# A change to a kernel

A Trainium2 kernel in raw Bass. Each change is traced through the code before it is run; then its result is given, and at the end why.

## The inputs

From the reference program:

~~~python
D_MODEL = 1024
BATCH = 1
SEQ = 1024
DEPTH = 1
CHUNK = 64
D_MIX = D_MODEL
SB_HEADS = 8
SB_HEAD_DIM = 64
D_SB = SB_HEADS * SB_HEAD_DIM
CONV_GROUPS = 8
D_CONV = D_MIX - D_SB
CONV_WIDTH = 3
Q_BLOCK = 128
D_IN_PROJ = 3 * D_SB + 3 * D_CONV
PEER_HEADS = 8
N_KEYS = 128
N_EXPERTS = N_KEYS * N_KEYS
D_KEY = 256
D_HALF = D_KEY // 2
TOPK_HALF = 16
TOPK = 16
TOKEN_BLOCK = 128
EPS = 1e-6
kernel_name = "hymba_stickbreak_shortconv_peer_block"
_drawn_inputs = setup_inputs
def setup_inputs(seed: int = 0) -> dict:
    key = jax.random.key(seed)
    ks = jax.random.split(key, 16)
    f32 = jnp.float32
    def gain(k, n):
        return (1.0 + 0.02 * jax.random.normal(k, (DEPTH, n))).astype(f32)
    return {
        "x": jax.random.normal(ks[0], (BATCH, SEQ, D_MODEL), f32),
        "norm1_g": gain(ks[1], D_MODEL),
        "w_in": jax.random.normal(ks[2], (DEPTH, D_MODEL, D_IN_PROJ), f32) * D_MODEL ** -0.5,
        "q_norm_g": gain(ks[3], SB_HEAD_DIM),
        "k_norm_g": gain(ks[4], SB_HEAD_DIM),
        "conv_w": jax.random.normal(ks[5], (DEPTH, CONV_WIDTH, D_CONV), f32) * CONV_WIDTH ** -0.5,
        "sb_out_g": gain(ks[6], D_SB),
        "conv_out_g": gain(ks[7], D_CONV),
        "w_out": jax.random.normal(ks[8], (DEPTH, D_MIX, D_MODEL), f32) * D_MIX ** -0.5,
        "norm2_g": gain(ks[9], D_MODEL),
        "peer_w_q": jax.random.normal(ks[10], (DEPTH, D_MODEL, PEER_HEADS * D_KEY), f32) * D_MODEL ** -0.5,
        "peer_sub_keys": jax.random.normal(ks[11], (DEPTH, 2, N_KEYS, D_HALF), f32) * D_HALF ** -0.5,
        "peer_u": jax.random.normal(ks[12], (DEPTH, N_EXPERTS, D_MODEL), f32) * D_MODEL ** -0.5,
        "peer_v": jax.random.normal(ks[13], (DEPTH, N_EXPERTS, D_MODEL), f32) * 0.5,
    }
def setup_inputs(seed=0):
    import zlib
    import numpy as np
    out = dict(_drawn_inputs(seed))
    spreads = {}
    factors = {'q_norm_g': 11.161,
     'k_norm_g': 15.521,
     'conv_out_g': 2.81,
     'sb_out_g': 5.178,
     'norm2_g': 3.55}
    for name, (base, spread) in spreads.items():
        noise = np.random.default_rng([zlib.crc32(name.encode()), seed]).standard_normal(out[name].shape)
        drawn = base * np.exp(spread * noise) if base else spread * noise
        out[name] = __import__('jax').numpy.asarray(drawn.astype(out[name].dtype))
    for name, factor in factors.items():
        out[name] = (out[name] * factor).astype(out[name].dtype)
    return out
~~~

## The kernel

This version passes the check below. Parts that the changes do not touch are left out, as marked.

~~~python
from contextlib import ExitStack
import concourse.bass as bass
from concourse import mybir
F32 = mybir.dt.float32
U32 = mybir.dt.uint32
I32 = mybir.dt.int32
ALU = mybir.AluOpType
ACT = mybir.ActivationFunctionType
AX_X = mybir.AxisListType.X
P = 128
D = 1024
S = 1024
BLOCKS = S // P
KD = D // P
HEADS = 8
DH = 64
DSB = HEADS * DH
CH = DSB // P
SCALE = DH ** -0.5
PH = 8
TOPK = 16
NKEYS = 128
PICKS = PH * TOPK
HALF = P // 2
PAIRS = PICKS // 2
QUARTERS = 4
QPICKS = PICKS // QUARTERS
SLOTS = 8
U_HOLD, V_HOLD = 5, SLOTS
TURN = U_HOLD + V_HOLD
CELLS = TURN + 1
W_SLOTS = 3
X_SLOTS = 3
H_SLOTS = 2
G_SLOTS = 4
S_SLOTS = 7
MIX_LAG = 3
PIECES = 48
HELD = 11
EARLY = 32
SPARE = 5
TURN_OVER = SPARE + W_SLOTS
X_AT = (28, 30)
SPARE_END = 4 * TURN_OVER - W_SLOTS
FIRST_HELD = PIECES - HELD
FIRST_ROOM = FIRST_HELD - 6
LOAD_FROM = 8
WARM = 22
EPS = 1e-6
MASKED = -1e30
TAKEN = -3e38
MAGIC = float(0x5F3759DF)
SUPER = (1, 1, 2, 2, 2)
FIRST = [sum(SUPER[:f]) for f in range(len(SUPER))]
WHEN = [(-1, -1, 10), (8, 66, 84), (72, 224, 262), (262, 470, 514), (521, 732, 775)]
RANK_TIME = [0, 2, 4, 7, 9, 11, 14, 15, 17, 20, 25]
RANK_LEAD = 34
STORE_LATER, LOAD_LATER = 6, 10
X_LATE = 4
H2_AT = {3: 266, 5: 518, 7: 790}
PIECE_K, PIECE_V, PIECE_CONV, PIECE_OUT, PIECE_PEER = 4, 8, 12, 24, 32
EARLY_PICKS, FIRST_GATES, FIRST_PICKS = PIECE_PEER + 5, PIECE_PEER + 8, PIECE_PEER + 10
SOON = TOPK // 2
C_G1, C_CONV, C_GCV, C_GSB, C_GQ, C_GK, C_G2, C_END = 0, 8, 20, 24, 28, 29, 30, 38
def super_of(b):
    return max(f for f in range(len(SUPER)) if FIRST[f] <= b)
def heads_at_once(b):
    return max(1, min(HEADS, S // (P * (b + 1)) // 2 * 2))
def passes(b):
    return HEADS // heads_at_once(b)
PASS0 = [sum(passes(b) for b in range(b0)) for b0 in range(BLOCKS + 1)]
def cell(t):
    return U_HOLD * (t % TURN) % TURN
def home(f, j):
    if j >= FIRST_HELD:
        return "held", j - FIRST_HELD
    if f == 0:
        return ("early", j % CELLS) if j < EARLY else ("stream", 0)
    if f == 1 and j < SPARE_END and j % TURN_OVER < SPARE:
        return "spare", j % TURN_OVER
    if j >= FIRST_ROOM:
        kind, room = divmod(j - FIRST_ROOM, 3)
        if f <= room + 1:
            return ("vals", "keys")[kind], room + 1
    return "stream", 0
STREAM = [(f, j) for f in range(len(SUPER)) for j in range(PIECES) if home(f, j)[0] == "stream"]
PLACED = ([(0, j) for j in range(FIRST_HELD, PIECES)] + [(1, j) for j in range(SPARE)]
          + [(1, j) for j in range(FIRST_ROOM, FIRST_HELD)])
def piece_at(n, j):
    if n == 2 and PIECE_OUT <= j < PIECE_PEER:
        return PIECE_OUT + (0, 1, 4, 5, 2, 3, 6, 7)[j - PIECE_OUT]
    return j
def front_steps(f):
    n, blocks = SUPER[f], range(FIRST[f], FIRST[f] + SUPER[f])
    piece = (2.8, 2.0)[n - 1] * n
    def w(*pieces):
        if n == 1:
            return [(piece, ("w", j)) for j in pieces]
        return [(piece / 2, (half, j)) for j in pieces for half in ("v", "w")]
    def pause(ticks):
        return 0.0, ("pause", ticks)
    main = [(1.0, ("norm", blocks[0]))]
    for b in blocks[1:]:
        main += [pause(X_LATE if b >= X_SLOTS + 2 else 0), (1.0, ("norm", b))]
    main += [pause(1), (6.0, ("root1", blocks[0])), pause(6)]
    main += [(2.0, ("h_scale", b)) for b in blocks] + [pause(2)]
    main += [(3.0, ("h", b)) for b in blocks] + [(3.0, ("hT", b)) for b in blocks] + [pause(4)]
    main += w(*range(PIECE_V)) + [(1.0, ("qk_square", b)) for b in blocks] + w(8)
    main += [(6.0, ("qk_root", blocks[0]))] + w(9, 10) + [(3.0, ("qk_scale", b)) for b in blocks] + w(11)
    conv = []
    for c in range(CH):
        j = PIECE_CONV + 3 * c
        if n == 2 and c == 0:
            conv += w(j, j + 1) + [(3.0, ("qk_turn", blocks[0]))] + w(j + 2)
            conv += [(2.0 * n, ("conv", c)), (3.0, ("qk_turn", blocks[1]))]
        else:
            conv += w(*range(j, j + 3)) + [(2.0 * n, ("conv", c))]
    turns = [(b, p) for b in blocks for p in range(passes(b))]
    if n == 1:
        main += [pause(2), (3.0, ("qk_turn", blocks[0]))]
        attend = []
        for b, p in turns:
            attend += [(4.0, ("scores", b, p)), (6.0, ("stick", b, p)), (3.0, ("turn", b, p)),
                       (2.0, ("values", b, p))]
        attend += [(2.0, ("sb_turn", blocks[0])), (1.0, ("sb_sum", blocks[0])), (4.0, ("root2", blocks[0]))]
        main += conv[:3] + attend[:1] + conv[3:5] + attend[1:2] + conv[5:] + attend[2:3] + [(2.0, ("conv_sum",))]
        rest = attend[3:]
        a = 6 if f else 4
        main += rest[:-a]
        main += w(24) if f == 0 else []
        for step, j in zip(rest[-a:], range(25 if f == 0 else 24, 28)):
            main += [step] + w(j)
        main += rest[len(rest) - a + (4 if f else 3):]
        main += [(1.5, ("add", 1, 0)), (1.5, ("add", 1, 1))]
        main += w(*range(28, 32)) + [(1.5, ("add", 0, 0)), (1.5, ("add", 0, 1))]
    else:
        main += conv[:-3] + [(4.0, ("scores", *turns[0]))] + conv[-3:]
        for s in range(len(turns) + 3):
            if s >= 3:
                b, p = turns[s - 3]
                main += [(2.0, ("values", b, p))]
            if 2 <= s < len(turns) + 2:
                main += [(3.0, ("turn", *turns[s - 2]))]
            if s >= 3 and p == passes(b) - 1:
                main += [(2.0, ("sb_turn", b))]
            if 0 < s < len(turns):
                main += [(4.0, ("scores", *turns[s]))]
            if 1 <= s < len(turns) + 1:
                main += [(6.0, ("stick", *turns[s - 1]))]
            if s == 1:
                main += [(2.0, ("conv_sum",))]
            if s >= 3 and p == passes(b) - 1:
                main += [(1.0, ("sb_sum", b))]
        main += [(4.0, ("root2", blocks[0]))]
        for half in range(2):
            for part in (1, 0):
                j = 24 + 4 * half + 2 * (1 - part)
                main += w(j, j + 1) + [(1.5 * n, ("add", part, half))]
    main += [pause(2 if n == 2 else 0)] + [(4.0, ("x_turn", b)) for b in blocks]
    main += [(2.0 if n == 2 else 0.0, ("g2", blocks[0]))] if f else []
    main += [(1.0, ("h2_square", b)) for b in blocks]
    main += [(4.0, ("h2_root", blocks[0])), (2.0, ("h2", blocks[0]))]
    main += [(0.0, ("h2_copy", blocks[0]))] if f else []
    lag, peers = (1 if f == 0 else 2), []
    for j in range(PIECES - PIECE_PEER + lag):
        if j < PIECES - PIECE_PEER:
            peers += w(PIECE_PEER + j)
        if f == 0 and j % 4 == 0 and j:
            peers.insert(len(peers) - 1, (0.5, ("part", j - lag)))
            peers.insert(len(peers) - 1, (1.0, ("key_scores", j // 4 - 1)))
        elif f == 0 and j == 2:
            peers.insert(len(peers) - 1, (0.5, ("part", j - lag)))
            peers.insert(len(peers) - 1, (0.0, ("key_scores_half",)))
        elif j >= lag:
            peers += [(0.5, ("part", j - lag))]
            if (j - lag) % 4 == 3:
                peers += [(1.0, ("key_scores", (j - lag) // 4))]
    if f:
        split = 1 + max(k for k, (_, step) in enumerate(peers) if step == ("key_scores", 0))
        return main + peers[:split], peers[split:]
    place = {step: 1 + k for k, (_, step) in enumerate(peers)}
    head, e, g, z = (place[step] for step in (("key_scores", 0), ("w", EARLY_PICKS), ("w", FIRST_GATES), ("w", FIRST_PICKS)))
    once = [(1.0, (name, *part)) for name, *part in (
        ("first_rank", 0), ("first_rank", 1), ("first_turn",), ("later_rank",), ("later_sums",), ("gate", 0, 0), ("later_look",),
        ("turn_picks", 0, 0))]
    return (main + peers[:head] + [(0.0, ("h2_copy", 0))] + once[:2] + peers[head:e] + once[2:5] + peers[e:g] + once[5:6]
            + peers[g:z] + once[6:]), peers[z:]
def rank_steps(b, q):
    names = [("rank", 0), ("rank", 1), ("rank", 2), ("combine", 0), ("combine", 1), ("combine", 2), ("gate",),
             ("look_up", 0), ("look_up", 1), ("look_up", 2), ("turn_picks",)]
    return [(1.0, (name, b, q, *part)) for name, *part in names]
VECTOR_RANK = {"rank": 1.9, "combine": 1.9, "look_up": 1.8}
VECTOR_SPARE = 1.2
def vector_load(out):
    busy, over = {}, 0.0
    for tick in range(BLOCKS * PICKS):
        for f, name, *args in out.get(tick, ()):
            n = SUPER[f]
            if name == "stick":
                over += 3.6 * heads_at_once(args[0]) * P * (args[0] + 1) / S
            over += {"root1": 2.4, "hT": 1.4, "qk_root": 2.4 + 1.3 * n, "qk_scale": 1.3, "conv": 1.3 + 0.7 * n, "sb_turn": 0.7,
                     "root2": 2.4, "add": 0.8 * n, "x_turn": 1.4, "h2_root": 2.4, "h2": 2.6}.get(name, 0.0)
        busy[tick] = over
        over = max(0.0, over - VECTOR_SPARE)
    return busy
def timetable():
    out = {}
    for f in range(len(SUPER)):
        a, middle, z = WHEN[f]
        for steps, lo, hi in zip(front_steps(f), (a, middle), (middle, z)):
            pauses = sum(step[1] for _, step in steps if step[0] == "pause") if hi > lo else 0
            total, so_far, paused = sum(length for length, _ in steps), 0.0, 0
            for length, step in steps:
                if step[0] == "pause":
                    paused += step[1] if hi > lo else 0
                    continue
                out.setdefault(lo + paused + int((hi - lo - pauses) * so_far / total), []).append((f, *step))
                so_far += length
    for b, tick in H2_AT.items():
        out.setdefault(tick, []).extend([(super_of(b), name, b) for name in ("g2", "h2", "h2_copy")])
    busy = vector_load(out)
    for r in range(1, BLOCKS * QUARTERS):
        before = -2
        b, q = divmod(r, QUARTERS)
        for (_, step), k in zip(rank_steps(b, q), RANK_TIME):
            start = QPICKS * r - RANK_LEAD
            tick = start + k if start >= 0 else -1 + k * (QPICKS * r - 10) // RANK_TIME[-1]
            if step[0] in VECTOR_RANK and start >= 0:
                soon = max(before + 1, tick)
                tick = min(range(soon, soon + 4), key=lambda at: (round(busy.get(at, 0.0), 1), at))
                busy[tick] = busy.get(tick, 0.0) + VECTOR_RANK[step[0]]
            before = tick = max(before, tick)
            out.setdefault(tick, []).append((super_of(b), *step))
    return out
STEPS = timetable()
TICKS = BLOCKS * PICKS
END = TICKS + 2 + MIX_LAG
def scored(b, q):
    f = super_of(b)
    return 4 * FIRST[f] + q * SUPER[f] + (b - FIRST[f]) + 1
def nth(b, q):
    return QUARTERS * b + q + 1
def score_slot(b, q):
    return 3 + q if b % 2 else q % 3
def score_slot_before(b, q):
    if b % 2:
        return nth(b - 2, q) if b > 1 else 0
    if q == 3:
        return nth(b, 0)
    return nth(b - 2, 3 if q == 0 else q) if b else 0
def build(nc, x, wstream, chan, keys, table, out):
    with ExitStack() as ctx:
        def sb(name, shape, dt=F32):
            return ctx.enter_context(nc.sbuf_tensor(name, shape, dt))
        def ps(name, shape):
            return ctx.enter_context(nc.psum_tensor(name, shape, F32))
        def sem(name):
            return ctx.enter_context(nc.semaphore(name))
        ring = sb("ring", [P, CELLS, D])
        w_ring = sb("w_ring", [P, W_SLOTS, 1024])
        w_held = sb("w_held", [P, HELD, 1024])
        kT = sb("kT", [P, CH, S])
        vals_sb = sb("vals_sb", [P, BLOCKS, DSB])
# ... lines 264 to 275 left out
        gmask = sb("gmask", [P, G_SLOTS, HALF])
        wmask = sb("wmask", [P, SLOTS, HALF])
        stack = sb("stack", [P, HALF])
        ident = sb("ident", [P, P])
# ... lines 280 to 305 left out
        invh = sb("invh", [P, 2])
        dots = sb("dots", [P, SLOTS])
        sb_sq = scores[:, 1, :]
        squares = rd
# ... lines 310 to 328 left out
        w_in = [sem(f"w_in{i}") for i in range(W_SLOTS)]
        early_in = [sem(f"early_in{i}") for i in range(CELLS)]
        held_in = sem("held_in")
        spare_in = [sem(f"spare_in{i}") for i in range(SPARE)]
# ... lines 333 to 344 left out
        qk_norm = sem("qk_norm")
        qk_turned = sem("qk_turned")
        qkT_ready = sem("qkT_ready")
        xc_kept = sem("xc_kept")
        u_ready = sem("u_ready")
        cv_ready = sem("cv_ready")
        cvT_ready = sem("cvT_ready")
        cv_ss = sem("cv_ss")
        z_psum = sem("z_psum")
        beta_ready = sem("beta_ready")
        a_ready = sem("a_ready")
        a_turned = sem("a_turned")
        aT_ready = sem("aT_ready")
        av_done = sem("av_done")
        sb_squared = sem("sb_squared")
        sb_summed = sem("sb_summed")
        sbT_ready = sem("sbT_ready")
        added = sem("added")
        x_turned = sem("x_turned")
        h2T_ready = sem("h2T_ready")
        h2_squared = sem("h2_squared")
        invh_ready = sem("invh_ready")
        pq_ready = sem("pq_ready")
        s_part = sem("s_part")
        s_ready = sem("s_ready")
        s_half = sem("s_half")
        idx_ready = sem("idx_ready")
        idx_turned = sem("idx_turned")
        idx_kept = sem("idx_kept")
        soon_ready = sem("soon_ready")
        soon_turned = sem("soon_turned")
        soon_kept = sem("soon_kept")
        gate_kept = sem("gate_kept")
        sum_kept = sem("sum_kept")
        gate_arg = sem("gate_arg")
        gate_exp = sem("gate_exp")
        h2_ready = sem("h2_ready")
        h2_copied = sem("h2_copied")
        uv_in = [sem(f"uv_in{i}") for i in range(SLOTS)]
        dots_done = sem("dots_done")
        gmask_ready = sem("gmask_ready")
        gelu_done = sem("gelu_done")
        wmask_ready = sem("wmask_ready")
        pair_done = sem("pair_done")
        acc_free = sem("acc_free")
        x_free = sem("x_free")
        half_summed = sem("half_summed")
        last_half = sem("last_half")
        g2_set = sem("g2_set")
        y_out = [sem(f"y_out{i}") for i in range(2)]
        own_v = sem("own_v")
        def wait(eng, s, value):
            if value > 0:
                eng.wait_ge(s, value)
        def grid(ap, n):
            return ap.rearrange("p (a b) -> p a b", a=n)
        def spread(ap, n):
            return ap.unsqueeze(2).to_broadcast([ap.shape[0], ap.shape[1], n])
        def heads_of(b, p):
            m, n = heads_at_once(b), P * (b + 1)
            return [(h, 0 if m == 1 else (h % 2) * 512 + (h % m) // 2 * n) for h in range(p * m, (p + 1) * m)]
        def weights(f, j):
            kind, at = home(f, j)
            if kind == "keys":
                return kT[:, :, 2 * P * at:2 * P * (at + 1)]
            if kind == "vals":
                return vals_sb[:, 2 * at:2 * at + 2, :].rearrange("p t d -> p (t d)")
            if kind == "held":
                return w_held[:, at, :]
            if kind == "early":
                return ring[:, at, :]
            if kind == "spare":
                return (xs[:, 2, :], h2r[:, 1, 0, :], h2r[:, 1, 1, :],
                    scores[:, 3:5, :].rearrange("p s d -> p (s d)"), scores[:, 5:7, :].rearrange("p s d -> p (s d)"))[at]
            return w_ring[:, STREAM.index((f, j)) % W_SLOTS, :]
        def conv_banks(n, c):
            return (po[:], bank_a, bank_b) if n == 2 and c % 2 == 0 else (po[:], bank_c, bank_d)
        def conv_room(n):
            flat = (qT[:, 1, :, :].rearrange("p c t -> p (c t)"), scores[:, 1:3, :].rearrange("p s d -> p (s d)"))[n - 1]
            wide = n * P
            return flat[:, 0:wide], flat[:, wide:2 * wide], flat[:, 2 * wide:3 * wide + 2]
        def sticks(b, p):
            f = super_of(b)
            return (rb, rc) if SUPER[f] == 1 or (PASS0[b] + p - PASS0[FIRST[f]]) % 2 == 0 else spare
        def span(ap, b):
            m, n = heads_at_once(b), P * (b + 1)
            return ap[:, 0:n] if m == 1 else grid(ap[:], 2)[:, :, 0:m // 2 * n]
        def by_head(ap, b, lo, hi):
            m, n = heads_at_once(b), P * (b + 1)
            if m == 1:
                return ap[:, lo:n + hi]
            return grid(ap[:], 2)[:, :, 0:m // 2 * n].rearrange("p k (a n) -> p k a n", n=n)[:, :, :, lo:n + hi]
        def raw(i):
            return (rd[:], cvT[:].rearrange("p c t -> p (c t)"))[i]
        def place(t):
            b, q, r, i = t // PICKS, t % PICKS // QPICKS, t % QPICKS // 2, t % 2
            return b, q, i, r
        def staged(b):
            return rb if b % 2 else h2r[:, 0, 0, :]
        def g2_place(b):
            return pz if b else acc
        def finish_tick(b):
            return PICKS * (b + 1) + 1
        block = ctx.enter_context(nc.Block())
        @block.sync
        def _(sp):
            def source(f, j):
                here = wstream[piece_at(SUPER[f], j)]
                return here.rearrange("p (c d) -> p c d", c=CH) if home(f, j)[0] == "keys" else here
            def piece(m):
                if m >= W_SLOTS:
                    f, j = STREAM[m - W_SLOTS]
                    sp.wait_ge(piece_done, f * PIECES + j + 1)
                f, j = STREAM[m]
                sp.dma_start(weights(f, j), source(f, j)).then_inc(w_in[m % W_SLOTS], 16)
            def early_piece(j):
                wait(sp, piece_done, j - CELLS + 1)
                sp.dma_start(weights(0, j), source(0, j)).then_inc(early_in[j % CELLS], 16)
            def placed_piece(f, j):
                kind, at = home(f, j)
                landed = spare_in[at] if kind == "spare" else {"held": held_in, "vals": room_in, "keys": room_in}[kind]
                sp.dma_start(weights(f, j), source(f, j)).then_inc(landed, 16)
            def load_x(b):
                wait(sp, x_free, b - X_SLOTS + 1)
                sp.dma_start(xs[:, b % X_SLOTS, :], x[b * P:(b + 1) * P, :]).then_inc(x_in[b % 2], 16)
            def store(b):
                for half in range(1 + (b == BLOCKS - 1)):
                    cols = slice(512 * half, D if b < BLOCKS - 1 else 512 * half + 512)
                    sp.wait_ge((acc_free, last_half)[half], (b + 1, 1)[half])
                    sp.dma_start(out[b * P:(b + 1) * P, cols], staged(b)[:, cols]).then_inc(y_out[b % 2], 16)
            def front(f, name, *args):
                if name == "w":
                    j = args[0]
                    if home(f, j)[0] == "stream" and STREAM.index((f, j)) + W_SLOTS < len(STREAM):
                        piece(STREAM.index((f, j)) + W_SLOTS)
                    if f == 0 and j + CELLS < EARLY:
                        early_piece(j + CELLS)
                    if f == 0 and 0 <= j - LOAD_FROM < len(PLACED):
                        placed_piece(*PLACED[j - LOAD_FROM])
                    if f == 0 and 0 <= j - EARLY + 2 * W_SLOTS < W_SLOTS:
                        piece(j - EARLY + 2 * W_SLOTS)
                    if f == 0 and j == PIECE_PEER:
                        load_x(1)
                    if home(f, j)[0] == "spare" and j + TURN_OVER < SPARE_END:
                        sp.wait_ge(piece_done, f * PIECES + j + 1)
                        placed_piece(f, j + TURN_OVER)
                    if f == 1 and j in X_AT:
                        sp.wait_ge(piece_done, PIECES + SPARE_END - SPARE + 1)
                        load_x(2 + X_AT.index(j))
            for b in range(SUPER[0]):
                load_x(b)
            sp.dma_start(chan_sb[:], chan).then_inc(chan_in, 16)
            for j in range(CELLS):
                early_piece(j)
            sp.dma_start(keysT[:], keys).then_inc(consts_in, 16)
            for k in range(-1, END):
                for step in STEPS.get(k, ()):
                    front(*step)
                for b in range(BLOCKS):
                    if k == min(finish_tick(b) + (0 if b % 2 else STORE_LATER), END - 1):
                        store(b)
                    if b >= X_SLOTS + 1 and k == finish_tick(b - X_SLOTS - 1) + MIX_LAG + (0 if b % 2 else LOAD_LATER):
                        load_x(b)
            for i in range(2):
                sp.wait_ge(y_out[i], 16 * (BLOCKS // 2 + i))
        @block.gpsimd
        def _(pool):
            nc.gpsimd.memset(ident[:], 0.0).then_inc(cleared, 1)
            nc.gpsimd.iota(iota_i, [[1, TOPK]], base=0, channel_multiplier=0).then_inc(iota_set, 1)
            pool.wait_ge(cleared, 1)
            nc.gpsimd.affine_select(out=ident[:], in_=ident[:], compare_op=ALU.not_equal, fill=1.0, base=0,
                                    pattern=[[-1, P]], channel_multiplier=1).then_inc(ident_set, 1)
            nc.gpsimd.memset(ones[:], 1.0).then_inc(ones_set, 1)
            nc.gpsimd.memset(band[:], 0.0).then_inc(cleared, 1)
            pool.wait_ge(cleared, 2)
            nc.gpsimd.affine_select(out=band[:], in_=band[:], compare_op=ALU.is_gt, fill=MASKED, base=0,
                                    pattern=[[-1, P]], channel_multiplier=1).then_inc(band_set, 1)
            nc.gpsimd.memset(stack[:], 0.0).then_inc(cleared, 1)
            pool.wait_ge(cleared, 3)
            nc.gpsimd.affine_select(out=stack[:], in_=stack[:], compare_op=ALU.not_equal, fill=1.0, base=0,
                                    pattern=[[-1, HALF]], channel_multiplier=1).then_inc(cleared, 1)
            pool.wait_ge(cleared, 4)
            nc.gpsimd.affine_select(out=stack[:], in_=stack[:], compare_op=ALU.not_equal, fill=1.0, base=-HALF,
                                    pattern=[[-1, HALF]], channel_multiplier=1).then_inc(stack_set, 1)
            for t in range(TICKS):
                b, q, i, r = place(t)
                if t == 0:
                    pool.wait_ge(soon_kept, 1)
                elif t == 2 * SOON or t and t % QPICKS == 0:
                    pool.wait_ge(idx_kept, nth(b, q))
                if t % 2 == 0:
                    wait(pool, pair_done, (t - V_HOLD) // 2 + 1)
                wait(pool, dots_done, t - U_HOLD + 1)
                nc.gpsimd.indirect_dma_start(
                    out=ring[:, cell(t):cell(t) + 2, :].rearrange("p c d -> p (c d)"), out_offset=None, in_=table,
                    in_offset=bass.IndirectOffsetOnAxis(ap=idx_t[:, q, i, r:r + 1], axis=0),
                ).then_inc(uv_in[t % SLOTS], 16)
        @block.tensor
        def _(pe):
            def turn(dst, src, tiles):
                for t in range(tiles):
                    mm = nc.tensor.transpose(dst[:, t * P:(t + 1) * P], src[:, t * P:(t + 1) * P], ident[:])
                return mm
            def by_rows(w, o, left, k0, first, last):
                for k in range(2):
                    mm = nc.tensor.matmul(o, left(k0 + k), w[:, k * 512:(k + 1) * 512],
                                          start=first and k == 0, stop=last and k == 1)
                return mm
            def by_columns(w, o, n, half_turned=0, ks=range(KD)):
                for k in ks:
                    if half_turned and k % 4 == 0:
                        pe.wait_ge(h2T_ready, half_turned + k // 4)
                    left = w[:, k // 2, k % 2 * P:(k % 2 + 1) * P] if len(w.shape) == 3 else w[:, k * P:(k + 1) * P]
                    mm = nc.tensor.matmul(o, left, hT[:, k, 0:n * P],
                                          start=(k == 0), stop=(k == KD - 1))
                return mm
            def key_scores(f, j):
                n, c = SUPER[f], j % 4
                pe.wait_ge(pq_ready, 16 * f + j - PIECE_PEER + 1)
                if c == 0:
                    wait(pe, s_ready, 4 * FIRST[f] + (j - PIECE_PEER) // 4 * n)
                    if f and j == PIECE_PEER:
                        pe.wait_ge(h2_ready, FIRST[f] + 1)
                for i in range(n):
                    o = bank_b if f == 0 and j < PIECE_PEER + 4 and c > 1 else (bank_a, bank_b)[i]
                    mm = nc.tensor.matmul(o[:, c * P:(c + 1) * P],
                                          pq[:, c * 256 + i * P:c * 256 + (i + 1) * P],
                                          keysT[:, (c % 2) * NKEYS:(c % 2 + 1) * NKEYS], start=True, stop=True)
                mm.then_inc(s_part, 1)
            def product(f, j, begins=True, ends=True):
                n, b0 = SUPER[f], FIRST[f]
                if begins:
                    product_waits(f, j)
                blocks = range(0 if begins else 1, n if ends else 1)
                ks = range(0 if begins else KD // 2, KD if ends else KD // 2)
                w = weights(f, j)
                if j < PIECE_CONV:
                    banks = ((bank_a, bank_b), (bank_c, bank_d), (bank_a, bank_b))[j // 4]
                    for i in blocks:
                        mm = by_rows(w, banks[i], lambda k: hT[:, k, i * P:(i + 1) * P], 2 * (j % 4),
                                     j % 4 == 0, j % 4 == 3)
                elif j < PIECE_OUT:
                    c, i = (j - PIECE_CONV) // 3, (j - PIECE_CONV) % 3
                    mm = by_columns(w, conv_banks(n, c)[i][:, 0:n * P], n, 0, ks)
                elif j < PIECE_PEER:
                    piece = piece_at(n, j) - PIECE_OUT
                    part, half, k = piece // 4, piece % 4 // 2, piece % 2
                    for i in blocks:
                        o = ((bank_a, bank_b), (bank_c, bank_d))[part][half if n == 1 else i]
                        src = (lambda c: cvT[:, c, i * P:(i + 1) * P], lambda c: qT[:, i, c, :])[part]
                        mm = by_rows(w, o, src, 2 * k, k == 0, k == 1)
                else:
                    mm = by_columns(w, (bank_c, bank_d, po[:])[j % 3][:, 0:n * P], n,
                                    2 * (b0 + n) - 1 if j == PIECE_PEER else 0, ks)
                if ends:
                    mm.then_inc(piece_done, 1)
            def product_waits(f, j):
                n, b0 = SUPER[f], FIRST[f]
                kind, at = home(f, j)
                if kind == "stream":
                    m = STREAM.index((f, j))
                    pe.wait_ge(w_in[m % W_SLOTS], 16 * (m // W_SLOTS + 1))
                elif kind == "early":
                    pe.wait_ge(early_in[at], 16 * (j // CELLS + 1))
                elif kind == "held":
                    pe.wait_ge(held_in, 16 * HELD)
                elif kind == "spare":
                    pe.wait_ge(spare_in[at], 16 * (j // TURN_OVER + 1))
                else:
                    pe.wait_ge(room_in, 16 * (FIRST_HELD - FIRST_ROOM))
                if j < PIECE_CONV:
                    if j in (0, 2):
                        pe.wait_ge(hT_ready, 2 * (b0 + n) - (1 if n == 1 and j == 0 else 0))
                    if j == 0:
                        wait(pe, s_ready, 4 * b0)
                    if j == PIECE_V:
                        pe.wait_ge(q_kept, f + 1)
                elif j < PIECE_OUT:
                    c, i = (j - PIECE_CONV) // 3, (j - PIECE_CONV) % 3
                    if n == 2 and j == PIECE_CONV + 1:
                        pe.wait_ge(v_kept, b0 + n)
                    if j == (PIECE_CONV + 1 if n == 1 else PIECE_CONV + 4):
                        pe.wait_ge(qkT_ready, 2 * (b0 + n))
                    if n == 1:
                        wait(pe, (xc_kept, u_ready, cv_ready)[i], 4 * f + c)
                    elif i == 0:
                        wait(pe, xc_kept, 4 * f + c)
                    elif c > 1:
                        pe.wait_ge((u_ready, cv_ready)[i - 1], 4 * f + c - 1)
                elif j < PIECE_PEER:
                    piece = piece_at(n, j) - PIECE_OUT
                    part, half, k = piece // 4, piece % 4 // 2, piece % 2
                    if j == PIECE_OUT:
                        pe.wait_ge(cvT_ready, 4 * (f + 1))
                        pe.wait_ge(beta_ready, PASS0[b0 + n])
                    if part == 1 and half == 0 and k == 0:
                        pe.wait_ge(sbT_ready, b0 + n)
                    if n == 2 and half == 1 and k == 0:
                        pe.wait_ge(added, 4 * b0 + 2 + 2 * part)
                else:
                    wait(pe, pq_ready, 16 * f + j - PIECE_PEER - 2)
            def g2_rows(b):
                for k in range(KD):
                    mm = nc.tensor.matmul(g2_place(b)[:, k * P:(k + 1) * P],
                                          chan_sb[:, C_G2 + k:C_G2 + k + 1].to_broadcast([P, P]), ident[:],
                                          start=True, stop=True)
                mm.then_inc(g2_set, 1)
            def front(f, name, *args):
                n, b0 = SUPER[f], FIRST[f]
                b = args[0] if args else 0
                i = b - b0
                if name == "h":
                    pe.wait_ge(h_ready, b + 1)
                    wait(pe, hT_ready, 2 * b0)
                    if i:
                        wait(pe, s_ready, 4 * b0)
                        wait(pe, h2_ready, b0)
                    for half in range(2):
                        cols = slice(512 * half, 512 * half + 512)
                        turn((pt, pz)[i][:, cols], (rb, rc)[i][:, cols], KD // 2).then_inc(h_turned, 1)
                if name == "v":
                    product(f, args[0], ends=False)
                if name == "w":
                    product(f, args[0], begins=n == 1)
                if name == "part":
                    key_scores(f, PIECE_PEER + args[0])
                if name == "qk_turn":
                    pe.wait_ge(qk_norm, b + 1)
                    pe.wait_ge(k_kept, f + 1)
                    wait(pe, qkT_ready, 2 * b)
                    turn(pt, (rb, rc)[i], 8).then_inc(qk_turned, 1)
                if name == "conv_sum":
                    pe.wait_ge(cvT_ready, 4 * f + 4)
                    small_bank("sums")
                    for t in range(n):
                        for c in range(CH):
                            mm = nc.tensor.matmul(sum_cols[:, t:t + 1],
                                                  squares[:, c * 256 + t * P:c * 256 + (t + 1) * P], ones[:],
                                                  start=(c == 0), stop=(c == CH - 1))
                    mm.then_inc(cv_ss, 1)
                if name == "scores":
                    p, keys_n = args[1], P * (b + 1)
                    pe.wait_ge(qkT_ready, 2 * b + 2)
                    pe.wait_ge(v_kept, b0 + n)
                    if n == 2:
                        pe.wait_ge(cv_ready, 4 * f + CH - 1)
                    wait(pe, beta_ready, PASS0[b] + p)
                    here, m = heads_of(b, p), heads_at_once(b)
                    query = lambda h: qT[DH * (h % 2):DH * (h % 2) + DH, i, h // 2, :]
                    key = lambda h, lo, hi: kT[DH * (h % 2):DH * (h % 2) + DH, h // 2, lo:hi]
                    if m > 1:
                        for h, o in here if b else ():
                            nc.tensor.matmul(pz[:, o:o + b * P], query(h), key(h, 0, b * P), start=h % m < 2, stop=False)
                        for half in range(2):
                            last = grid(pz[:, half * 512:half * 512 + m // 2 * keys_n], m // 2)[:, :, b * P:keys_n]
                            nc.tensor.matmul(last, ident[:], band[:].unsqueeze(1).to_broadcast([P, m // 2, P]),
                                             start=(b == 0), stop=False)
                        for h, o in here:
                            mm = nc.tensor.matmul(pz[:, o + b * P:o + keys_n], query(h), key(h, b * P, keys_n),
                                                  start=False, stop=h % m >= m - 2)
                    for h, o in here if m == 1 else ():
                        for lo in range(0, keys_n, 512):
                            hi = min(keys_n, lo + 512)
                            mm = nc.tensor.matmul(pz[:, o + lo:o + hi], query(h), key(h, lo, hi), start=True,
                                                  stop=hi < keys_n)
                        mm = nc.tensor.matmul(pz[:, o + keys_n - P:o + keys_n], ident[:], band[:],
                                              start=False, stop=True)
                    mm.then_inc(z_psum, 1)
                if name == "turn":
                    p = args[1]
                    pe.wait_ge(a_ready, PASS0[b] + p + 1)
                    wait(pe, aT_ready, PASS0[b] + p)
                    if p == 0:
                        pe.wait_ge(cv_ready, 4 * f + CH)
                    here = sticks(b, p)[0]
                    for h, o in heads_of(b, p):
                        mm = turn(pt[:, o:o + P * (b + 1)], here[:, o:o + P * (b + 1)], b + 1)
                    mm.then_inc(a_turned, 1)
                if name == "values":
                    p = args[1]
                    pe.wait_ge(aT_ready, PASS0[b] + p + 1)
                    if p == 0:
                        wait(pe, sbT_ready, b)
# ... lines 728 to 773 left out
            def small_bank(what):
                wait(pe, idx_kept, small_uses["picks"])
                wait(pe, gate_kept, small_uses["picks"])
                wait(pe, sum_kept, small_uses["sums"])
                small_uses[what] += 1
            def mix(p):
# ... lines 780 to 789 left out
                for half in range(2):
                    for i in range(2):
                        slot = (2 * p + i) % SLOTS
                        mm = nc.tensor.matmul(acc[HALF * i:HALF * i + HALF, half * 512:(half + 1) * 512],
                                              wmask[:, slot, :],
                                              ring[:, cell(2 * p + i) + 1, half * 512:(half + 1) * 512],
                                              start=False, stop=(p % PAIRS == PAIRS - 1))
                    if p == BLOCKS * PAIRS - 1 and half == 0:
                        mm.then_inc(half_summed, 1)
                mm.then_inc(pair_done, 1)
            pe.wait_ge(ident_set, 1)
            pe.wait_ge(ones_set, 1)
# ... lines 802 to 815 left out
        def _(act):
            copy = ACT.Copy
            def front(f, name, *args):
# ... lines 819 to 902 left out
                if f == 0 and name == "key_scores" and args[0] == 0:
# ... lines 904 to 906 left out
                    nc.scalar.activation(dots[:, 1:2], ones[:], ACT.Exp)
                elif name == "key_scores":
                    q = args[0]
                    act.wait_ge(s_part, 16 * f + 4 * q + 4)
# ... lines 911 to 928 left out
            def gate_mask(p):
                if 2 * p % QPICKS == 0:
                    b, q, _, _ = place(2 * p)
                    act.wait_ge(gate_kept, nth(b, q))
                for t in (2 * p, 2 * p + 1):
                    b, q, i, r = place(t)
                    a = nc.scalar.activation(gmask[:, t % G_SLOTS, :], stack[:], copy,
                                             scale=gate_t[:, q, i, r:r + 1])
                a.then_inc(gmask_ready, 1)
            def weigh(p):
                lo = 2 * p % SLOTS
                act.wait_ge(dots_done, 2 * p + 2)
                nc.scalar.activation(dots[:, lo:lo + 2], dots[:, lo:lo + 2], ACT.Gelu).then_inc(gelu_done, 1)
                act.wait_ge(gmask_ready, p + 1)
                act.wait_ge(gelu_done, p + 1)
                for t in (2 * p, 2 * p + 1):
                    slot = t % SLOTS
                    a = nc.scalar.activation(wmask[:, slot, :], gmask[:, t % G_SLOTS, :], copy,
                                             scale=dots[:, slot:slot + 1])
                a.then_inc(wmask_ready, 1)
            def finish(b):
                cols = slice(0, D if b < BLOCKS - 1 else 512)
                if b < BLOCKS - 1:
                    act.wait_ge(pair_done, (b + 1) * PAIRS)
                else:
                    act.wait_ge(half_summed, 1)
                    act.wait_ge(y_out[b % 2], 16 * (b // 2))
                nc.scalar.activation(staged(b)[:, cols], acc[:, cols], copy).then_inc(acc_free, 1)
# ... lines 957 to 973 left out
        def _(dve):
            V = nc.vector
            count = {"here": 0}
            def step(ins):
                ins.then_inc(own_v, 1)
                count["here"] += 1
            def settle(but=0):
                wait(dve, own_v, count["here"] - but)
# ... lines 982 to 1000 left out
            def stick(b, p):
                dve.wait_ge(beta_ready, PASS0[b] + p + 1)
                n = P * (b + 1)
                stay, leave = sticks(b, p)
                for h, o in heads_of(b, p):
                    back = leave[:, o:o + n][:, ::-1]
                    step(V.tensor_tensor_scan(back, back, back, 1.0, ALU.mult, ALU.bypass))
                settle()
                a = by_head(stay, b, 0, -1)
                V.tensor_tensor(a, a, by_head(leave, b, 1, 0), ALU.mult).then_inc(a_ready, 1)
            def best(c, lo):
                return sum_v[:, c, lo:lo + 8]
            def add_lists(room):
                first = top_v[:, 0:4:2, :].unsqueeze(3).to_broadcast([P, 2, TOPK, TOPK])
                second = top_v[:, 1:4:2, :].unsqueeze(2).to_broadcast([P, 2, TOPK, TOPK])
                step(V.tensor_tensor(room.rearrange("p (h i j) -> p h i j", h=2, i=TOPK), first, second, ALU.add))
# ... lines 1017 to 1057 left out
            def first_turn():
                dve.wait_ge(soon_turned, 1)
                V.tensor_copy(idx_t[:, 0, :, 0:SOON], grid(pick_cols, 2)[:, :, 0:SOON]).then_inc(soon_kept, 1)
            def later_rank():
                here = lambda c: scores[:, score_slot(0, 0), c * NKEYS:(c + 1) * NKEYS]
                for c in range(4):
                    step(V.match_replace(here(c), top_v[:, c, 0:8], here(c), TAKEN))
                for c in range(4):
                    settle(3)
                    step(V.max(top_v[:, c, 8:16], here(c)))
                for c in range(4):
                    settle(3)
                    step(V.max_index(top_i[:, c, 8:16], top_v[:, c, 8:16], here(c)))
# ... lines 1071 to 1159 left out
                def matches(h):
                    step(V.tensor_tensor(grid(room, 32), iota_f[:].unsqueeze(1).to_broadcast([P, 32, TOPK]),
                                         spread(at(h), TOPK), ALU.is_equal))
                def times(h):
                    step(V.tensor_tensor(match, match, top_f[:, 2 * h:2 * h + 2, :].unsqueeze(2)
                                         .to_broadcast([P, 2, TOPK, TOPK]), ALU.mult))
                def looked_up(h):
                    step(V.tensor_reduce(at(h), grid(room, 32), AX_X, ALU.add))
# ... lines 1168 to 1319 left out
            def dot(t):
                b, _, i, _ = place(t)
                u = ring[:, cell(t), :]
                if t % PICKS == 0:
                    dve.wait_ge(h2_copied, b + 1)
                dve.wait_ge(uv_in[t % SLOTS], 16 * (t // SLOTS + 1))
                V.tensor_tensor_reduce(u, u, h2r[:, b % H_SLOTS, i, :], 1.0, 0.0, ALU.mult, ALU.add,
                                       dots[:, t % SLOTS:t % SLOTS + 1]).then_inc(dots_done, 1)
            def finish_half(b):
                dve.wait_ge(pair_done, (b + 1) * PAIRS)
                dve.wait_ge(y_out[b % 2], 16 * (b // 2))
                V.tensor_copy(staged(b)[:, 512:D], acc[:, 512:D]).then_inc(last_half, 1)
# ... lines 1332 to 1344 left out
def kernel(x, norm1_g, w_in, q_norm_g, k_norm_g, conv_w, sb_out_g, conv_out_g, w_out, norm2_g, peer_w_q,
# ... lines 1346 to 1349 left out
    def by_rows(w):
        n = w.shape[1] // 512
        w = w.reshape(4, 2, P, n, 512).transpose(3, 0, 2, 1, 4)
        return w.reshape(4 * n, P, 1024)
    def by_columns(w):
        n = w.shape[1] // P
        return w.reshape(KD, P, n, P).transpose(2, 1, 0, 3).reshape(n, P, 1024)
    def conv_first(pieces):
        return pieces.reshape(2, 2, 2, P, 1024)[:, ::-1].transpose(1, 0, 2, 3, 4).reshape(8, P, 1024)
# ... lines 1359 to 1378 left out
    ins = [nc.dram_tensor(k, v.shape, F32, kind="ExternalInput").ap() for k, v in arrays.items()]
    out = nc.dram_tensor("y_out_dram", (S, D), F32, kind="ExternalOutput").ap()
# ... lines 1381 to 1384 left out
~~~

## The check

Each version is built for the chip and then run in the instruction-level simulator with its race detector on. The run must end, and the outputs must be finite and agree with the reference within bounds. A version can fail by a data race, a semaphore race, a deadlock, NaN or inf, wrong values, a read of memory that it has not written, or a refusal by the build. The simulator fills memory that was never written with NaN and refuses most reads of bytes that still belong to an earlier tile.

## Change 1, to the kernel above

~~~diff
--- before.py
+++ after.py
@@ -26,7 +26,7 @@
 QUARTERS = 4
 QPICKS = PICKS // QUARTERS
 SLOTS = 8
-U_HOLD, V_HOLD = 5, SLOTS
+U_HOLD, V_HOLD = 6, 7
 TURN = U_HOLD + V_HOLD
 CELLS = TURN + 1
 W_SLOTS = 3
@@ -70,7 +70,7 @@
     return HEADS // heads_at_once(b)
 PASS0 = [sum(passes(b) for b in range(b0)) for b0 in range(BLOCKS + 1)]
 def cell(t):
-    return U_HOLD * (t % TURN) % TURN
+    return -t * pow(U_HOLD, -1, TURN) % TURN
 def home(f, j):
     if j >= FIRST_HELD:
         return "held", j - FIRST_HELD
@@ -532,9 +532,12 @@
                     pool.wait_ge(soon_kept, 1)
                 elif t == 2 * SOON or t and t % QPICKS == 0:
                     pool.wait_ge(idx_kept, nth(b, q))
-                if t % 2 == 0:
+                if cell(t) > 0:
                     wait(pool, pair_done, (t - V_HOLD) // 2 + 1)
-                wait(pool, dots_done, t - U_HOLD + 1)
+                if cell(t) + 2 < CELLS:
+                    wait(pool, dots_done, t - U_HOLD + 1)
+                elif t >= TURN:
+                    pool.wait_ge(pair_done, (t - TURN) // 2 + 1)
                 nc.gpsimd.indirect_dma_start(
                     out=ring[:, cell(t):cell(t) + 2, :].rearrange("p c d -> p (c d)"), out_offset=None, in_=table,
                     in_offset=bass.IndirectOffsetOnAxis(ap=idx_t[:, q, i, r:r + 1], axis=0),
~~~

### Trace

1. The hunks, in order.
 - Constants: `U_HOLD, V_HOLD` go from 5, 8 to 6, 7. `TURN` stays 13 and `CELLS` 14, so `ring` keeps its shape and `j % CELLS` for the early weights is unaltered.
 - `cell(t)`: a new map from gather number to ring cell, read by the gather, `dot` and `mix`.
 - Pool loop: the `pair_done` wait now depends on `cell(t) > 0` instead of even t. The `dots_done` wait depends on `cell(t) + 2 < CELLS`, with a `pair_done` wait in the other branch.

2. The map. 6·11 = 66 = 5·13 + 1, so `pow(6, -1, 13)` is 11, and `-t * 11 % 13` equals 2t mod 13. Gathers 0 to 6 start at 0, 2, 4, 6, 8, 10, 12. Gathers 7 to 12 start at 1, 3, 5, 7, 9, 11, and gather 13 is back at 0. Each fills two cells, at most 12 and 13, so the slice stays within 14 cells.

3. Who held the cells before? The U half of t takes cell(t). A V half there came from cell(t)−1, and 2·7 = 14 = 1 mod 13, so that was t−7. The V half takes cell(t)+1, last the U of t−6, since −12 = 1 mod 13. These match the new holds of 7 and 6.

4. First trips.
 - t=6 takes cells 12 and 13. `(6-7)//2+1` is 0 and t < 13, so nothing is awaited; both cells are new to the gathers.
 - t=7 takes 1 and 2: V of 0 and U of 1. It waits for `pair_done` 1 and `dots_done` 2, both exact.
 - t=8 takes 3 and 4: V of 1 and U of 2. It waits for pair 1 and dots 3, sufficient.
 - t=9 takes 5 and 6: V of 2 needs pair 2, and `(9-7)//2+1` is 2.

5. Are the ends covered? At t=13, cell 0 is never a V cell, so its last holder is U of 0; `dots_done` 8 covers that and U of 7 in cell 1. At t=19, cell 12 held V of 12 and cell 13 held V of 6. The waits are pair 7 and pair 4, and seven pairs cover both. The last, t=1023, has 2046 mod 13 = 5: `pair_done` 509 covers t ≤ 1017, including V of 1016, and `dots_done` 1018 covers U of 1017.

6. Could the early weights still be read in the ring? `early_piece` fills all 14 cells irrespective of `cell`, and t=0 still waits for `soon_kept`. The front places the first rank steps after peer-projection pieces that follow `EARLY` = 32, so gather 0 is no earlier than before.

7. Could two gathers share `uv_in[t % 8]` in flight? The Trainium skill's DMA page warns that increments from two DMAs on one semaphore may satisfy a wait early. Gather t therefore needs dot t−8 past its wait. With `dots_done` at t−5, dot t−6 is done. In the cell-12 branch, t=32 waits `(25)//2+1` = 13 pairs, so t ≤ 25 is done, past 24. Each pair's products follow `weigh`, which waits for `dots_done` 2p+2.

8. Do `dots` and `wmask` lose hidden protection? `weigh(p)` writes slots that `mix(p-4)` read and waits only on `dots_done`, `gmask_ready` and `gelu_done`. The chain runs through gather 2p, which used to wait for p−3 pairs. Now even t gives `(2p-7)//2+1` = p−3. When cell(2p) is 0, as at t=26, t=25 has cell 11 and waited for 10 = 13−3 already in Pool program order. For odd t, such as 13, gather 12 waited for `(5)//2+1` = 3 pairs, covering slot 5's former user t=5. Closed.

9. Does the tighter hold deadlock? Odd t now waits for pair (t−7)//2; t=7 needs `mix(0)`, previously first demanded by t=8. `mix(0)` needs gathers 0 and 1 and whatever PE issues before it. Its tick is left out in part; `finish_tick` places a block's finish three ticks after its last pair's first gather, and with `MIX_LAG` added `mix(p)` falls likely no later than about 2p+6. Dots through 2p+6 need only gathers through 2p+6, whose wait is for pair p−1. One tick of slack goes, but no cycle appears in the printed lines.

10. Operands: the gather's out slice still spans two adjacent cells of one tile, and `mix` reads `cell(2 * p + i) + 1` under the same map. No new operand appears.

11. Weighing: the riskiest access is the gather at cell 0 or 12 with a wait removed. `wait(pool, dots_done, t - U_HOLD + 1)` closes the former, and the pair wait on t−7 the latter. The remaining risk is a cycle through the unseen tick loops. The forecast is a pass.

Verdict before the run: it passes the check (chance of passing: 87 in 100).

### Result

The version passed the check.

## Why change 1 passed

A near version failed with a data race:

~~~text
RaceCondition: Single-core race (core 0)
WRITE(ring) without proper synchronization with prior op WRITE(ring) that updates uv_in1 to 16, but this WRITE only waited on uv_in1 >= 0. Both are SDMA packets (numbered per (queue, engine) ring, over the whole run, in the order their producers registered them): prior is packets on SWDGE queue 0 (qPoolDynamic) engines 0,1,2,3,4,5,6,7,8,9,10,11,12,13,14,15 (#1 on engine 0); current is packets on SWDGE queue 0 (qPoolDynamic) engines 0,1,2,3,4,5,6,7,8,9,10,11,12,13,14,15 (#3 on engine 0): same ring (engine 0), but no packet from #1 up to (not including) #3 carries DMB or WB, and a bit on the lat [cut]
[cut]
~~~

From that version to this one:

~~~diff
--- before.py
+++ after.py
@@ -71,5 +71,5 @@
 PASS0 = [sum(passes(b) for b in range(b0)) for b0 in range(BLOCKS + 1)]
 def cell(t):
-    return U_HOLD * (t % TURN) % TURN
+    return -t * pow(U_HOLD, -1, TURN) % TURN
 def home(f, j):
     if j >= FIRST_HELD:
~~~

The place most easily broken is the agreement between the hold constants and the map. With `U_HOLD, V_HOLD = 6, 7`, the Pool waits claim that gather t reuses the V half of t−7 and the U half of t−6.

`-t * pow(U_HOLD, -1, TURN) % TURN` is 2t mod 13. Since 2·7 = 14 = 1 mod 13, cell(t) last held V of t−7. Since −2·6 = −12 = 1 mod 13, cell(t)+1 last held U of t−6. Cells 0 and 13 are the ends: cell 0 holds only U halves and cell 13 only V halves, which is what the two branches allow for.

The near version kept `U_HOLD * (t % TURN) % TURN`, that is 6t mod 13. Gather 1 then takes cells 6 and 7, and gather 3 takes 5 and 6. At t=3 both wait values are negative (`pair_done` −1, `dots_done` −2), so nothing is awaited. The message names a write of `ring` updating `uv_in1` and a later write; `uv_in1` and the packet numbers make these, likely, gathers 1 and 3.

The deciding rule is the code's: the reuse distance must be no shorter than the hold in the wait; under 6t mod 13 the U half that cell(t)+1 last held is that of t−2, not t−6. The Trainium skill's DMA page adds that queue order does not order two DMA writes.

The trace in hindsight. The forecast was right. Step 3 decided it, by deriving t−7 and t−6 from the map, and steps 4 and 5 checked the waits with numbers at t=7, 8, 9, 13, 19 and 1023. 

Step 6 rests partly on the left-out first rank lines, and step 9 infers the tick of `mix` and of the finish from `finish_tick` and `MIX_LAG` while those loops are not printed. The pass settles step 9's doubt about a cycle in the simulator; a run on the chip is not run. Step 8, on the `wmask` slots, closes on printed waits. Step 7's cell-12 case takes it that `mix` follows `weigh`, whose wait is left out, but the printed `dots_done` wait of the gather before covers it too: at t=31 it is for 26.

To carry over. When the holds of a two-cell ring change, recompute from the cell map which earlier gather last filled each of the two cells, and compare both distances, and the end cells, with the wait formulas.
